# A change to a kernel

A Trainium2 kernel in raw Bass. Each change is traced through the code before it is run; then its result is given, and at the end why.

## The inputs

From the reference program:

~~~python
D_MODEL = 1024
BATCH = 1
SEQ = 512
DEPTH = 2
N_MIXERS = 2
EPS = 1e-6
M_HEADS = 8
M_QK_DIM = D_MODEL // (2 * M_HEADS)
M_V_DIM = D_MODEL // M_HEADS
M_CHUNK = 64
GATE_CAP = 15.0
M_IN = 2 * M_HEADS * M_QK_DIM + M_HEADS * M_V_DIM + D_MODEL + 2 * M_HEADS
A_HEAD_DIM = 64
A_Q_HEADS = D_MODEL // A_HEAD_DIM
A_KV_HEADS = 2
A_GROUP = A_Q_HEADS // A_KV_HEADS
WINDOW = 128
A_BLOCK = 128
A_IN = (A_Q_HEADS + 2 * A_KV_HEADS) * A_HEAD_DIM
D_FF = int(math.ceil(8 * D_MODEL / 3 / 128)) * 128
CONV_W = 3
N_MLSTM_LAYERS = (DEPTH + 1) // 2
N_ATTN_LAYERS = DEPTH // 2
kernel_name = "hybrid_mlstm_swa_sink_convffn"
_drawn_inputs = setup_inputs
def setup_inputs(seed: int = 0) -> dict:
    key = jax.random.key(seed)
    ks = jax.random.split(key, 24)
    nrm = lambda k, shape, s: jax.random.normal(k, shape, jnp.float32) * s
    LM, LA = N_MLSTM_LAYERS, N_ATTN_LAYERS
    f_bias = jnp.broadcast_to(jnp.linspace(3.0, 6.0, M_HEADS), (LM, M_HEADS)) + nrm(ks[2], (LM, M_HEADS), 0.1)
    i_bias = nrm(ks[3], (LM, M_HEADS), 0.1)
    gain = lambda k: 1.0 + nrm(k, (DEPTH, D_MODEL), 0.02)
    return {
        "x": nrm(ks[0], (BATCH, SEQ, D_MODEL), 1.0),
        "m_w_in": nrm(ks[1], (LM, D_MODEL, M_IN), D_MODEL ** -0.5),
        "m_gate_bias": jnp.stack([i_bias, f_bias], axis=1),
        "m_head_norm": 1.0 + nrm(ks[4], (LM, M_HEADS * M_V_DIM), 0.02),
        "m_w_out": nrm(ks[5], (LM, M_HEADS * M_V_DIM, D_MODEL), (M_HEADS * M_V_DIM) ** -0.5),
        "a_w_in": nrm(ks[6], (LA, D_MODEL, A_IN), D_MODEL ** -0.5),
        "a_b_in": nrm(ks[7], (LA, A_IN), 0.02),
        "a_sinks": nrm(ks[8], (LA, A_Q_HEADS), 0.5),
        "a_w_out": nrm(ks[9], (LA, A_Q_HEADS * A_HEAD_DIM, D_MODEL), (A_Q_HEADS * A_HEAD_DIM) ** -0.5),
        "a_b_out": nrm(ks[10], (LA, D_MODEL), 0.02),
        "norm_mix_pre": gain(ks[11]),
        "norm_mix_post": gain(ks[12]),
        "norm_ffn_pre": gain(ks[13]),
        "norm_ffn_post": gain(ks[14]),
        "f_w_up": nrm(ks[15], (DEPTH, D_MODEL, 2 * D_FF), D_MODEL ** -0.5),
        "f_conv_w": nrm(ks[16], (DEPTH, CONV_W, D_FF), CONV_W ** -0.5),
        "f_conv_b": nrm(ks[17], (DEPTH, D_FF), 0.02),
        "f_w_down": nrm(ks[18], (DEPTH, D_FF, D_MODEL), D_FF ** -0.5),
    }
def setup_inputs(seed=0):
    import zlib
    import numpy as np
    out = dict(_drawn_inputs(seed))
    spreads = {}
    factors = {'m_head_norm': 2.68, 'a_sinks': 7.666, 'norm_ffn_post': 3.2, 'f_conv_b': 3.316}
    for name, (base, spread) in spreads.items():
        noise = np.random.default_rng([zlib.crc32(name.encode()), seed]).standard_normal(out[name].shape)
        drawn = base * np.exp(spread * noise) if base else spread * noise
        out[name] = __import__('jax').numpy.asarray(drawn.astype(out[name].dtype))
    for name, factor in factors.items():
        out[name] = (out[name] * factor).astype(out[name].dtype)
    return out
~~~

## The kernel

This version passes the check below. Parts that the changes do not touch are left out, as marked.

~~~python
from contextlib import ExitStack
import concourse.bass as bass
from concourse import mybir
F32 = mybir.dt.float32
F32R = mybir.dt.float32r
BF16 = mybir.dt.bfloat16
ALU = mybir.AluOpType
ACT = mybir.ActivationFunctionType
P = 128
EPS = 1e-6
GATE_CAP = 15.0
MASKED = -1.0e30
# ... lines 13 to 15 left out
def trunk(nc, x, x_turned, columns, m_w_in, m_gate_bias, m_w_out, a_w_in, a_sinks, a_w_out,
          a_b_out, norm_mix_pre, norm_mix_post, norm_ffn_pre, norm_ffn_post, f_w_up, f_w_down, out):
    S, D = x.shape[1], x.shape[2]
    NB = S // P
    KT = D // P
    FF = f_w_down.shape[1]
    FT = FF // P
    MH = m_gate_bias.shape[2]
    DK, DV = D // (2 * MH), D // MH
    DH = 64
    QH = a_sinks.shape[1]
    KVH = (a_w_in.shape[2] // DH - QH) // 2
    HALF = 512
    ROWS = 2 * MH
    NS = 2 * NB
    HG = MH // 2
    AG = 4
    ASTEPS = QH // AG
    assert NB == 4 and KT == 8 and FT == 22 and MH == 8 and DV == P and DK == 64 and KVH == 2
    QK_UNITS, V_UNITS, O_UNITS = 2 * MH * DK // P, MH * DV * D // (P * D), D // P
# ... lines 36 to 38 left out
    G_V = 1 + QK_UNITS
    G_O = G_V + V_UNITS
    G_MOUT = G_O + O_UNITS
# ... lines 42 to 66 left out
        return counted(max(users, default=-1))
    def counted(g):
        return g + 1 + CREDIT
    with ExitStack() as ctx:
        def sb(name, shape, dt=F32):
            return ctx.enter_context(nc.sbuf_tensor(name, shape, dt))
        def sem(name):
            return ctx.enter_context(nc.semaphore(name))
        ps = ctx.enter_context(nc.psum_tensor("ps", [P, 8, HALF], F32))
# ... lines 76 to 83 left out
        arena = sb("arena", [P, 64 * 256 + 40])
        KB = 256
        ident = sb("ident", [P, P])
        causal = sb("causal", [P, P])
        ones = sb("ones", [P, 1])
# ... lines 89 to 94 stand in the diff
        VECS = 2 * 4 * FT + MH + A_UNITS
        vecs = sb("vecs", [P, VECS])
        g_col = sb("g_col", [P, KT])
        rs_col = sb("rs_col", [P, NB])
        u_all = [g[:].rearrange("p (h t) -> p h t", h=MH) for g in (g_post, g_pre)]
# ... lines 100 to 102 left out
        gate_b = sb("gate_b", [P, 2])
        hn_half = sb("hn_half", [P, MH])
        gt = sb("gt", [P, NB, 4, MH])
# ... lines 106 to 112 stand in the diff
        sink = sb("sink", [P, QH])
        asm = sb("asm", [P, 2, 6, AG])
        DV1 = DV + 1
        V = NB * MH * DV1
        v_tok = arena[:, 0:V].rearrange("p (c h v) -> p c h v", c=NB, h=MH)
        o_sig = arena[:, V:V + 16 * KB].rearrange("p (k t) -> p k t", k=KT)
        rows = arena[0:MH, V:V + 16 * KB].rearrange("p (r t) -> p r t", r=8)
        zrow = rows[:, 5]
        Q = V + 16 * KB
        qk_t = arena[:, Q:Q + 16 * KB].rearrange("p (k t) -> p k t", k=QK_UNITS)
        gated = arena[:, Q:Q + 4 * KB].rearrange("p (k t) -> p k t", k=KT)
# ... lines 124 to 133 stand in the diff
        va = arena[:, 20 * KB:22 * KB].rearrange("p (c f) -> p c f", c=NB)
        sc = arena[:, 22 * KB:30 * KB].rearrange("p (b j k) -> p b j k", b=2, j=AG)
        p_t = arena[:, 30 * KB:46 * KB].rearrange("p (b j k) -> p b j k", b=4, j=AG)
        b_out = arena[:, 60 * KB:64 * KB]
        hid = arena[:, 0:44 * KB].rearrange("p (f t) -> p f t", f=FT)
        cv = arena[:, 44 * KB:48 * KB].rearrange("p (b t) -> p b t", b=2)
        tmp = arena[:, 48 * KB:52 * KB]
        zn = arena[:, 52 * KB:60 * KB].rearrange("p (b f) -> p b f", b=2)
# ... lines 142 to 148 stand in the diff
        gate_sum = arena[0:40, Q + 7 * HALF:Q + 8 * HALF]
        hid_pair = [[w[:, 2, j * HALF:(j + 1) * HALF] for w in (w_hi, w_lo)] for j in range(2)]
        raw_in = [sem(f"raw_in{i}") for i in range(4)]
        w_hi_done, w_lo_done, w_used = sem("w_hi_done"), sem("w_lo_done"), sem("w_used")
        x_in = [sem(f"x_in{i}") for i in range(NB)]
        gain_in = sem("gain_in")
        vec_in, const_in, bout_in = sem("vec_in"), sem("const_in"), sem("bout_in")
        xt_in = [sem(f"xt_in{i}") for i in range(1 + KT // 2)]
        g_col_in, w_first_in, wg_in = sem("g_col_in"), sem("w_first_in"), sem("wg_in")
        first_hi, even_hi, even_lo = sem("first_hi"), sem("even_hi"), sem("even_lo")
        x_hi, x_lo, x_sq, sum_done = sem("x_hi"), sem("x_lo"), sem("x_sq"), sem("sum_done")
        ss_mm, rs_done, os_done, oh_mm = sem("ss_mm"), sem("rs_done"), sem("os_done"), sem("oh_mm")
        out_done = sem("out_done")
        half_sq, half_bias, yg_done = sem("half_sq"), sem("half_bias"), sem("yg_done")
        pool_done = sem("pool_done")
        act_chain, dve_chain = sem("act_chain"), sem("dve_chain")
        y_done, rs_post, rs_pre = sem("y_done"), sem("rs_post"), sem("rs_pre")
        yb_done, h_done = sem("yb_done"), sem("h_done")
        zn_done, zt_done, z_hi, z_lo = sem("zn_done"), sem("zt_done"), sem("z_hi"), sem("z_lo")
        cv0, cv1, cv2 = (sem(n) for n in ("cv0", "cv1", "cv2"))
        silu_done, hid_done = sem("silu_done"), sem("hid_done")
# ... lines 170 to 175 stand in the diff
        row_ready = sem("row_ready")
        row_act = sem("row_act")
        e_raw, e_exp, st_mm, w_done, n_mm, num_done, c_done, sq_done = (
            sem(n) for n in ("e_raw", "e_exp", "st_mm", "w_done", "n_mm", "num_done",
                             "c_done", "sq_done"))
        o_tanh, o_done = sem("o_tanh"), sem("o_done")
        fac_dve, fac_act = sem("fac_dve"), sem("fac_act")
        hs_done, ht_mm, gated_done, op_hi, op_lo = (
            sem(n) for n in ("hs_done", "ht_mm", "gated_done", "op_hi", "op_lo"))
        va_mm, va_done, s_mm, mx_done, p_done, pt_mm, pt_done, pv_mm, o_hi, o_lo = (
            sem(n) for n in ("va_mm", "va_done", "s_mm", "mx_done", "p_done", "pt_mm", "pt_done",
                             "pv_mm", "o_hi", "o_lo"))
        pn_done = sem("pn_done")
        qb_mm = sem("qb_mm")
        t_mm, t_hi, t_lo, inv_done = sem("t_mm"), sem("t_hi"), sem("t_lo"), sem("inv_done")
# ... lines 191 to 196 left out
        def products(n):
            last = [G_MOUT + KT, G_DOWN[0] + FT, G_AOUT + KT, G_DOWN[1] + FT][n // NB] - 1
            return (w_used, counted(last)) if n % NB == NB - 1 else (y_done, n - n // NB + 1)
# ... lines 200 to 209 left out
                    ("pre", NB - 1), ("turn", NB - 1, 0), ("turn", NB - 1, 1)]
        AT_STEPS = NB * ASTEPS
        WORK = [[w for w in block_work(s) if w[1] >= 0] for s in range(AT_STEPS + 1)]
# ... lines 213 to 221 stand in the diff
        def a_bank(n):
            return (0, 1, 2, 3, 2, 3, 5, 6, 7, 5)[n]
        def pair(s, j):
# ... lines 225 to 232 left out
        def _(sp):
# ... lines 234 to 237 left out
            def load_free(g):
                last = [q for q in range(g) if SLOT[q] % 4 == SLOT[g] % 4 and DMAS[q]]
                if last:
                    sp.wait_ge(w_lo_done, counted(last[-1]))
            def gains(post, pre):
                if post is not None:
                    nc.sync.dma_start(g_post[:], post.partition_broadcast(P)).then_inc(gain_in, 16)
                if pre is not None:
                    nc.sync.dma_start(g_pre[:], pre.partition_broadcast(P)).then_inc(gain_in, 16)
# ... lines 247 to 260 left out
            sp.wait_ge(pool_done, 1)
# ... lines 262 to 267 left out
            nc.sync.dma_start(sink[:], a_sinks[0].partition_broadcast(P)).then_inc(const_in, 16)
            nc.sync.dma_start(vecs[:], columns[:, KT:]).then_inc(vec_in, 16)
            for n in range(FIRST, QK_UNITS):
                g = g_qk(n)
# ... lines 272 to 279 stand in the diff
                load_free(G_V + n)
                load(G_V + n, w_k[:, 2 * kp:2 * kp + 2, VC + half * HALF:VC + (half + 1) * HALF],
                     raw[:, SLOT[G_V + n] % 4].rearrange("p (k c) -> p k c", k=2))
            OC = VC + MH * DV
            for n in range(O_UNITS):
                load_free(G_O + n)
                load(G_O + n, w_k[:, :, OC + n * P:OC + (n + 1) * P],
                     raw[:, SLOT[G_O + n] % 4].rearrange("p (k c) -> p k c", k=KT))
# ... lines 288 to 297 stand in the diff
                for j in range(4):
                    load_free(up + j)
                    tile = FT * (j % 2) + j // 2
                    load(up + j, w_up[:, :, tile * P:(tile + 1) * P],
                         raw[:, j].rearrange("p (k c) -> p k c", k=KT))
                with sp.Fori(1, FT // 2) as i:
                    for j in range(4):
                        sp.wait_ge(w_lo_done, i * 4 + counted(up + j - 4))
# ... lines 306 to 311 left out
                with sp.Fori(1, (FT - TAIL) // 2) as i:
                    for j in range(2):
                        sp.wait_ge(w_lo_done, i * 2 + counted(down + j - 2))
# ... lines 315 to 320 left out
            sp.wait_ge(zn_done, NB)
# ... lines 322 to 348 left out
            for b in range(NB):
                for half in range(2 if b == NB - 1 else 1):
                    hs = slice(half * HALF, (half + 1) * HALF) if b == NB - 1 else slice(0, D)
                    sp.wait_ge(h_done, 3 * NB + b + half + 1)
                    nc.sync.dma_start(out[0, b * P:(b + 1) * P, hs], h[:, b, hs]).then_inc(out_done, 16)
            sp.wait_ge(out_done, 16 * (NB + 1))
        @block.gpsimd
        def _(pool):
            nc.gpsimd.memset(ones[:], 1.0).then_inc(w_used, CREDIT)
# ... lines 358 to 374 left out
            nc.gpsimd.tensor_scalar(hn_half[:], head_norm, 0.5, None, ALU.mult).then_inc(pool_done, 1)
# ... lines 376 to 379 left out
            pool.wait_ge(row_ready, 2)
            nc.gpsimd.dma_start(u_dram.ap().rearrange("c h t -> h c t"),
                                u_rows[:].rearrange("h (c t) -> h c t", t=P)).then_inc(u_out, 16)
# ... lines 383 to 397 stand in the diff
                pool.wait_ge(w_lo_done, counted(G_AIN + n - 1))
                nc.gpsimd.tensor_tensor(w_lo[:, s], raw[:, s % 4], w_hi[:, s].bitcast(F32),
                                        ALU.subtract).then_inc(w_lo_done, 1)
            for s in range(AT_STEPS):
                b, lo = s % 2, P if s < ASTEPS else 0
                pool.wait_ge(inv_done, s + 1)
                nc.gpsimd.tensor_tensor(sc[:, b, :, lo:], sc[:, b, :, lo:],
                                        asm[:, b, 5].unsqueeze(2).to_broadcast([P, AG, 2 * P - lo]),
                                        ALU.mult).then_inc(pn_done, 1)
        @block.scalar
        def _(act):
            chain = [0]
            def link(ins):
                chain[0] += 1
                ins.then_inc(act_chain, 1)
                act.wait_ge(act_chain, chain[0])
            def split_hi(g):
                s = SLOT[g]
                act.wait_ge(raw_in[s % 4], landed(g))
                act.wait_ge(w_used, freed(g))
                nc.scalar.copy(w_hi[:, s], raw[:, s % 4]).then_inc(w_hi_done, 1)
# ... lines 419 to 423 left out
            def norm_post(n, b, bank, biased=False):
# ... lines 425 to 427 left out
                else:
                    act.wait_ge(*products(n))
# ... lines 430 to 448 left out
            for k in range(KT):
                m, cols = k // 2, slice(k % 2 * HALF, (k % 2 + 1) * HALF)
# ... lines 451 to 467 left out
            nc.scalar.activation(rs_row, rs_row, ACT.Exp, scale=-0.5).then_inc(rs_done, 1)
            link(nc.scalar.activation(rs_col[:], ps[:, 7, 0:NB], ACT.Ln, scale=1.0 / D, bias=eps_col[:, 0:1]))
            nc.scalar.activation(rs_col[:], rs_col[:], ACT.Exp, scale=-0.5).then_inc(rs_done, 1)
# ... lines 471 to 478 left out
            nc.scalar.activation(rows[:, 2], rows[:, 1], ACT.Ln, scale=1.0, bias=1.0)\
                .then_inc(row_act, 1)
            nc.scalar.preload_act_table_set(EXP_TANH_SET)
            act.wait_ge(row_ready, 2)
            for c in range(NB):
                cs = slice(c * P, (c + 1) * P)
                nc.scalar.activation(rows[:, 5, cs], rows[:, 4, cs], ACT.Exp,
                                     bias=u_rows[:, (c + 1) * P - 1:(c + 1) * P])
                nc.scalar.activation(rows[:, 6, cs], u_rows[:, cs], ACT.Exp,
                                     bias=decay[:, 0, c:c + 1])
            nc.scalar.activation(decay[:, 2], decay[:, 1], ACT.Exp)
# ... lines 490 to 499 stand in the diff
            for n in range(V_UNITS + 1):
                split_hi(G_V + n)
            act.wait_ge(gt_done, 1)
            def gated_hi(c, half):
                act.wait_ge(gated_done, 2 * c + half + 1)
                ks = slice(4 * half, 4 * half + 4)
                nc.scalar.copy(act_hi[:, ks, c * P:(c + 1) * P], gated[:, ks]).then_inc(op_hi, 1)
            def rms_heads(n, cols):
                act.wait_ge(fac_dve, n)
                link(nc.scalar.activation(fac[:, 1, cols], fac[:, 1, cols], ACT.Ln, scale=1.0 / DV,
# ... lines 510 to 544 stand in the diff
            for k in range(6, KT):
                split_hi(G_MOUT + k)
            for half in range(2):
# ... lines 548 to 566 left out
            def ffn(l):
                up, down = G_UP[l], G_DOWN[l]
                def hi_pair(i, t):
                    for q in range(2):
# ... lines 571 to 573 left out
                        act.wait_ge(w_used, i * 4 + counted(g - 4))
                        nc.scalar.copy(w_hi[:, 4 + s], raw[:, s]).then_inc(w_hi_done, 1)
                def conv(i, t):
                    f = i * 2 + t
                    act.wait_ge(w_used, i * 4 + counted(up + 2 * t))
                    nc.scalar.activation(cv[:, t], ps[:, 2 * t], ACT.Identity,
                                         scale=taps[l][:, 2, bass.ds(f, 1)],
# ... lines 581 to 650 left out
            def probs(s):
                b, blk = s % 2, s // ASTEPS
                lo = P if blk == 0 else 0
# ... lines 654 to 658 left out
            def turned(s):
                b, blk = s % 4, s // ASTEPS
                act.wait_ge(pt_mm, s + 1)
                lo = P if blk == 0 else 0
# ... lines 663 to 714 left out
        def _(dve):
            chain = [0]
            def link(ins):
                chain[0] += 1
                ins.then_inc(dve_chain, 1)
                dve.wait_ge(dve_chain, chain[0])
            def split_lo(g):
                s = SLOT[g]
                dve.wait_ge(w_hi_done, g + 1)
                nc.vector.tensor_tensor(w_lo[:, s], raw[:, s % 4], w_hi[:, s].bitcast(F32),
                                        ALU.subtract).then_inc(w_lo_done, 1)
# ... lines 726 to 761 left out
            for k in range(KT):
                m, cols = k // 2, slice(k % 2 * HALF, (k % 2 + 1) * HALF)
# ... lines 764 to 771 left out
                if k >= 1:
                    if k >= 2:
                        dve.wait_ge(sum_done, k - 1)
                    nc.vector.tensor_tensor(sq_sum, sq_sum, sq_new[:, k % 2], ALU.add).then_inc(sum_done, 1)
# ... lines 776 to 784 left out
            dve.wait_ge(w_used, counted(G_GATE))
            link(nc.vector.tensor_copy(gate_lo, ps[64:104, 5]))
            link(nc.vector.tensor_tensor(gate_sum, ps[0:40, 5], gate_lo, ALU.add))
            dve.wait_ge(rs_done, 1)
# ... lines 789 to 795 stand in the diff
            link(nc.vector.tensor_scalar(rows[:, 0], rows[:, 0], GATE_CAP, None, ALU.mult))
            link(nc.vector.tensor_scalar(rows[:, 1], rows[:, 2], -1.0, None, ALU.mult))
            link(nc.vector.tensor_tensor_scan(rows[:, 3], rows[:, 1], rows[:, 0], 0.0, ALU.add, ALU.max))
            for c in range(NB):
                cs = slice(c * P, (c + 1) * P)
# ... lines 801 to 814 left out
            dve.wait_ge(row_act, 2)
            dve.wait_ge(pool_done, 8)
            nc.vector.tensor_tensor(dsel[:], decay[:, 2].unsqueeze(1).to_broadcast([MH, MH, NB]),
                                    ident[0:MH, 0:MH].unsqueeze(2).to_broadcast([MH, MH, NB]),
                                    ALU.mult).then_inc(dsel_done, 1)
            dve.wait_ge(tr_mm, 1)
            link(nc.vector.tensor_copy(gt[:].rearrange("p c q h -> p (c q h)"), ps[:, 0, 0:NB * 4 * MH]))
# ... lines 822 to 831 stand in the diff
                                        ps[:, 4 + b].rearrange("p (h v) -> p h v", v=DV),
                                        rs_col[:, b:b + 1], None, ALU.mult).then_inc(v_done, 1)
            for n in range(2, V_UNITS):
# ... lines 835 to 848 left out
            dve.wait_ge(gt_done, 1)
            for b in range(NB):
                if b == 1:
                    split_lo(G_O)
                copy_v(1, b)
            def scale_o(s, ready, lo=0, hi=S):
# ... lines 855 to 908 stand in the diff
                link(nc.vector.reciprocal(fac[:, 0, cols], dm[:, c0:c1].rearrange("p c h -> p (c h)")))
                link(nc.vector.tensor_tensor(fac[:, 2, cols], fac[:, 0, cols], fac[:, 0, cols], ALU.mult))
                nc.vector.tensor_tensor(fac[:, 1, cols], fac[:, 2, cols],
                                        s2[:, c0:c1].rearrange("p c h -> p (c h)"),
                                        ALU.mult).then_inc(fac_dve, 1)
            def finish_factors(n, c0, c1):
                cols = slice(c0 * MH, c1 * MH)
                dve.wait_ge(fac_act, n)
                link(nc.vector.tensor_tensor(fac[:, 0, cols], fac[:, 0, cols], fac[:, 1, cols], ALU.mult))
            def scale_heads(c):
                hv = v_tok[:, c, :, 0:DV]
                f = fac[:, 0, c * MH:(c + 1) * MH].unsqueeze(2).to_broadcast([P, MH, DV])
                nc.vector.tensor_tensor(hv, hv, f, ALU.mult).then_inc(hs_done, 1)
            def gate_heads(c, half):
# ... lines 923 to 927 left out
                nc.vector.tensor_tensor(gated[:, ks], ps[:, 2 * (c % 2) + half]
                                        .rearrange("p (k t) -> p k t", t=P),
                                        o_sig[:, ks, c * P:(c + 1) * P], ALU.mult).then_inc(gated_done, 1)
            def gated_lo(c, half):
                dve.wait_ge(op_hi, 2 * c + half + 1)
                ks = slice(4 * half, 4 * half + 4)
                nc.vector.tensor_tensor(act_lo[:, ks, c * P:(c + 1) * P], gated[:, ks],
# ... lines 935 to 961 stand in the diff
            gate_heads(0, 1)
            scale_o(NS - 1, (w_used, counted(G_O + NS - 1)), S // 2, S)
            split_lo(G_MOUT + 3)
# ... lines 965 to 1001 left out
            def ffn(l):
# ... lines 1003 to 1029 left out
                def lo_hid(n):
                    dve.wait_ge(hid_hi, l * FT + n + 1)
                    j = n - (FT - TAIL)
                    hi, lo = (act_hi[:, j], act_lo[:, j]) if j >= 0 else hid_pair[n]
# ... lines 1034 to 1114 left out
            def masked_max(s):
                b, blk = s % 2, s // ASTEPS
                lo = P if blk == 0 else 0
# ... lines 1118 to 1120 left out
                for j in range(AG):
                    _, t, g = pair(s, j)
# ... lines 1123 to 1201 left out
        def _(pe):
# ... lines 1203 to 1221 left out
            def first_units(k):
                m, cols = k // 2, k % 2 * HALF
                pe.wait_ge(x_hi, k + 1)
                pe.wait_ge(*rounded(k))
                for n in range(FIRST):
                    cs = slice(cols + n * P, cols + (n + 1) * P)
                    nc.tensor.matmul(ps[:, n], w_hi[:, m, cs], act_hi[:, k], start=(k == 0), stop=False)
                pe.wait_ge(x_lo, k + 1)
                for n in range(FIRST):
                    cs = slice(cols + n * P, cols + (n + 1) * P)
                    nc.tensor.matmul(ps[:, n], w_hi[:, m, cs], act_lo[:, k], start=False, stop=False)
                pe.wait_ge(*((even_lo, m + 1) if k % 2 == 0 else (w_lo_done, counted(m))))
                for n in range(FIRST):
                    cs = slice(cols + n * P, cols + (n + 1) * P)
# ... lines 1236 to 1261 left out
            def v_unit(n):
# ... lines 1263 to 1283 left out
                ins.then_inc(w_used, 1)
            v_unit(0)
            pe.wait_ge(row_act, 2)
# ... lines 1287 to 1296 left out
            for n in range(2, V_UNITS):
                c = n - 2
                if c < NB:
                    if c >= 2:
                        pe.wait_ge(kw_done, c - 1)
                    else:
                        pe.wait_ge(pj_used, QK_UNITS)
                    for t in range(HG):
                        ins = nc.tensor.transpose(ps[:, 1 + c % 2, t * P:(t + 1) * P],
# ... lines 1306 to 1350 stand in the diff
                    ins = nc.tensor.transpose(ps[:, bank + k // 4, (k % 4) * P:(k % 4 + 1) * P],
                                              v_tok[:, c, k, 0:DV], ident[:])
                ins.then_inc(ht_mm, 1)
            pe.wait_ge(kw_done, NB)
            pe.wait_ge(gt_done, 1)
            keys(0)
            pe.wait_ge(v_done, 2 * NB)
            for s in range(NS):
                g = G_O + s
                pe.wait_ge(w_lo_done, counted(g))
                if s >= 2:
# ... lines 1362 to 1371 stand in the diff
                cs = slice(c * P, (c + 1) * P)
                for k in ks:
                    s = SLOT[g0 + k]
                    for half in range(2):
                        hs = slice(half * HALF, (half + 1) * HALF)
# ... lines 1377 to 1381 left out
                    if last:
                        ins.then_inc(w_used, 1)
                if not last and k == KT - 1:
                    ins.then_inc(y_done, 1)
            def out_block(c, bank, ks):
                for k in ks:
                    pe.wait_ge(op_lo, 2 * c + k // 4 + 1)
                    pe.wait_ge(w_lo_done, counted(G_MOUT + k))
                    out_part(c, bank, G_MOUT, [k], c == NB - 1)
            for c in range(NB):
# ... lines 1392 to 1395 left out
                bank = 4 + 2 * (c % 2)
# ... lines 1397 to 1403 left out
            def ffn(l, blocks_done, turn_last):
# ... lines 1405 to 1421 left out
                def down_part(s, pair, b, half, start, stop):
                    bs = slice(b * P, (b + 1) * P)
                    hs = slice(half * HALF, (half + 1) * HALF)
                    dst = ps[:, 2 * b + half]
                    hi, lo = pair
# ... lines 1427 to 1496 left out
            def scores(s):
# ... lines 1498 to 1501 left out
                lo = P if blk == 0 else 0
                for j in range(AG):
                    _, t, g = pair(s, j)
                    pr = slice(g * DH, (g + 1) * DH)
# ... lines 1506 to 1610 left out
def kernel(**inputs):
# ... lines 1612 to 1617 left out
    for name in _INS:
        a = np.ascontiguousarray(inputs[name])
        arrays[f"in_{name}"] = a
        args.append(nc.dram_tensor(f"in_{name}", a.shape, mybir.dt.from_np(a.dtype),
                                   kind="ExternalInput").ap())
# ... lines 1623 to 1627 left out
~~~

## The check

Each version is built for the chip and then run in the instruction-level simulator with its race detector on. The run must end, and the outputs must be finite and agree with the reference within bounds. A version can fail by a data race, a semaphore race, a deadlock, NaN or inf, wrong values, a read of memory that it has not written, or a refusal by the build. The simulator fills memory that was never written with NaN and refuses most reads of bytes that still belong to an earlier tile. The race detector takes semaphore waits and drains, with what follows from them, as order. Queue order serves between TensorE's matmuls and transposes, except in the row-tile case below; on another engine it does not order a compute instruction's write after an earlier compute instruction's read, whatever the distance. It also counts as data races, when nothing orders them, two engines on one PSUM bank and 32-partition quadrant, reads included; two matmuls from different row tiles of one tiling mode into one bank and quadrant; and two Pool instructions in which different Q7 cores both read or both write the same 16 partitions, the cores being counted from each operand's start partition. A wait on an engine's compute instruction covers its earlier compute instructions. Most reads of SBUF or PSUM bytes last written under another tensor's name are refused, padding included.

## Change 1, to the kernel above

~~~diff
--- before.py
+++ after.py
@@ -89,6 +89,7 @@
         band = sb("band", [P, 2 * P])
         u_rows = sb("u_rows", [MH, S])
         u_dram = nc.dram_tensor("u_dram", [NB, MH, P], F32, kind="Internal")
+        s_dram = nc.dram_tensor("s_dram", [MH, S], F32, kind="Internal")
         junk = sb("junk", [P, HG, P], BF16)
         stat = sb("stat", [P, 2, 4])
         eps_col = sb("eps_col", [P, 1])
@@ -106,7 +107,7 @@
         dm = sb("dm", [P, NB, MH])
         s2 = sb("s2", [P, NB, MH])
         fac = sb("fac", [P, 3, NB * MH])
-        dtmp = sb("dtmp", [P, HG])
+        dtmp = sb("dtmp", [P, MH])
         decay_own = sb("decay_own", [P, HG, NB])
         decay = sb("decay", [MH, 3, NB])
         dsel = sb("dsel", [MH, MH, NB])
@@ -124,10 +125,11 @@
         K = Q + 16 * KB
         kw = arena[:, K:K + 8 * KB].rearrange("p (c f) -> p c f", c=NB)
         E = K + 8 * KB
-        ew = arena[:, E:E + 4 * KB].rearrange("p (b t q) -> p b t q", b=2, t=HG)
+        ew = arena[:, E:E + 8 * KB].rearrange("p (b h q) -> p b h q", b=2, h=MH)
         I = E + 4 * KB
-        itmp = arena[:, I:I + HG * DV1].rearrange("p (t q) -> p t q", t=HG)
-        C = arena[:, I + HG * DV1:I + 2 * HG * DV1].rearrange("p (t q) -> p t q", t=HG)
+        h_flat = h[:].rearrange("p b f -> p (b f)")
+        s_all = h_flat[:, D:D + HG * 3 * P].rearrange("p (t q) -> p t q", t=HG)
+        C = h_flat[:, D + HG * 3 * P:D + HG * 3 * P + HG * DV1].rearrange("p (t q) -> p t q", t=HG)
         q_t = arena[:, 0:16 * KB].rearrange("p (k t) -> p k t", k=KT)
         k_t = arena[:, 16 * KB:18 * KB]
         v_t = arena[:, 18 * KB:20 * KB]
@@ -142,7 +144,7 @@
         wg = arena[:, I:I + 2 * 32 * KT].rearrange("p (k c) -> p k c", k=KT)
         wg_pack = w_hi[:, 7].rearrange("p (k c) -> p k c", k=KT)
         x_t = h[:].rearrange("p b (j t) -> p (b j) t", t=S)
-        rs_row = h[:, NB - 1, 0:S]
+        rs_row = h[:, NB - 1, S:]
         sq_sum = arena[:, K:K + S]
         sq_new = arena[:, K + S:K + 3 * S].rearrange("p (b t) -> p b t", b=2)
         gate_lo = arena[0:40, Q + 6 * HALF:Q + 7 * HALF]
@@ -170,6 +172,7 @@
         hid_hi, hid_lo = sem("hid_hi"), sem("hid_lo")
         pj_used = sem("pj_used")
         u_out, u_in = sem("u_out"), [sem(f"u_in{i}") for i in range(2)]
+        s_out, s_in, qs_done = sem("s_out"), sem("s_in"), sem("qs_done")
         tr_mm, gt_done, dsel_done, dec_mm, kt_mm, kw_done = (
             sem(n) for n in ("tr_mm", "gt_done", "dsel_done", "dec_mm", "kt_mm", "kw_done"))
         v_mm, v_done = sem("v_mm"), sem("v_done")
@@ -213,9 +216,9 @@
         TURNS = [w for ws in WORK for w in ws if w[0] == "turn"]
         def turn_bank(n):
             return 5 - (n % 2 if n >= len(TURNS) - 4 else 0)
-        def four(s):
-            return [(s % 2 * 2 + t, g, 4 * (s % 2) + 2 * t + g) for t in range(2) for g in range(2)]
-        INTRA, INTER = (2, 5), (3, 4)
+        PAIRS = [(t, g, 2 * t + g) for t in range(HG) for g in range(2)]
+        def out_at(t, g):
+            return 2 + 2 * (t // 2) + g, slice(t % 2 * DV1, (t % 2 + 1) * DV1)
         STATE = slice(2 * DV1, 3 * DV1)
         def qk_bank(n):
             return n if n < FIRST else (6, 7, 1, 2)[n - FIRST]
@@ -272,8 +275,7 @@
                 load_free(g)
                 load(g, w_k[:, :, n * P:(n + 1) * P], raw[:, SLOT[g] % 4].rearrange("p (k c) -> p k c", k=KT))
             sp.wait_ge(sum_done, KT - 1)
-            for b in range(NB - 1):
-                nc.sync.dma_start(h[:, b], x[0, b * P:(b + 1) * P]).then_inc(x_in[b], 16)
+            nc.sync.dma_start(h[:, 0], x[0, 0:P]).then_inc(x_in[0], 16)
             VC = 2 * MH * DK
             for n in range(V_UNITS):
                 half, kp = n // 4, n % 4
@@ -288,10 +290,11 @@
             for k in range(KT):
                 load_free(G_MOUT + k)
                 load(G_MOUT + k, m_w_out[0, k * P:(k + 1) * P])
-            sp.wait_ge(e_raw, NS)
+            sp.wait_ge(e_raw, NB)
             gains(norm_mix_post[0], norm_ffn_pre[0])
             sp.wait_ge(os_done, O_UNITS + 1)
-            nc.sync.dma_start(h[:, NB - 1], x[0, (NB - 1) * P:]).then_inc(x_in[NB - 1], 16)
+            for b in range(1, NB):
+                nc.sync.dma_start(h[:, b], x[0, b * P:(b + 1) * P]).then_inc(x_in[b], 16)
             def ffn_loads(l):
                 up, down = G_UP[l], G_DOWN[l]
                 w_up = f_w_up[l].rearrange("(k p) n -> p k n", p=P)
@@ -383,15 +386,29 @@
             pool.wait_ge(u_out, 16)
             for c in range(2):
                 u_everywhere(c)
+            pool.wait_ge(row_act, 2)
+            nc.gpsimd.dma_start(s_dram.ap(), rows[:, 6]).then_inc(s_out, 16)
+            pool.wait_ge(s_out, 16)
+            for g in range(2):
+                nc.gpsimd.dma_start(s_all[g * DK:(g + 1) * DK], s_dram.ap()
+                                    .rearrange("(t g) q -> g t q", g=2)[g][:, P:].partition_broadcast(DK))\
+                    .then_inc(s_in, 16)
+            pool.wait_ge(s_in, 32)
             for n in range(O_UNITS):
                 if n in (2, 4):
-                    pool.wait_ge(e_raw, n)
+                    pool.wait_ge(e_raw, n // 2)
                     u_everywhere(n // 2 + 1)
                 for half in range(2 if n == O_UNITS - 1 else 1):
                     ts = slice(half * S // 2, (half + 1) * S // 2) if n == O_UNITS - 1 else slice(0, S)
                     pool.wait_ge(o_tanh, n + half + 1)
                     nc.gpsimd.tensor_scalar(o_sig[:, n, ts], o_sig[:, n, ts], hn_half[:, n:n + 1],
                                             hn_half[:, n:n + 1], ALU.mult, ALU.add).then_inc(o_done, 1)
+                if n in (1, 3, 5):
+                    c = n // 2 + 1
+                    pool.wait_ge(st_mm, c + 1)
+                    q_c = qk_t[:, 0:HG, c * P:(c + 1) * P]
+                    nc.gpsimd.tensor_tensor(q_c, q_c, s_all[:, :, (c - 1) * P:c * P], ALU.mult)\
+                        .then_inc(qs_done, 1)
             for n in range(2, 4):
                 s = SLOT[G_AIN + n]
                 pool.wait_ge(w_hi_done, G_AIN + n + 1)
@@ -490,10 +507,10 @@
             nc.scalar.activation(rows[:, 7], rows[:, 3], ACT.Exp, scale=-1.0).then_inc(row_act, 1)
             def squares(s):
                 c = s // 2
-                act.wait_ge(num_done, s + 1)
+                act.wait_ge(num_done, s // 2 + 1)
                 if s >= 1:
                     act.wait_ge(sq_done, s)
-                for n, (_, _, hd) in enumerate(four(s)):
+                for n, hd in enumerate(range(4 * (s % 2), 4 * (s % 2) + 4)):
                     ins = nc.scalar.activation(junk[:, n], v_tok[:, c, hd, 0:DV],
                                                ACT.Square, accum_out=s2[:, c, hd:hd + 1])
                 ins.then_inc(sq_done, 1)
@@ -510,35 +527,42 @@
                                           bias=eps_col[:, 0:1]))
                 nc.scalar.activation(fac[:, 1, cols], fac[:, 1, cols], ACT.Exp, scale=-0.5)\
                     .then_inc(fac_act, 1)
-            for s in range(NS):
-                act.wait_ge(e_raw, s + 1)
-                nc.scalar.activation(ew[:, s % 2], ew[:, s % 2], ACT.Exp).then_inc(e_exp, 1)
-                if s < NS - 1:
-                    split_hi(G_O + s + 1)
-                if s == NS - 2:
+            def exponents(c):
+                act.wait_ge(e_raw, c + 1)
+                nc.scalar.activation(ew[:, c % 2], ew[:, c % 2], ACT.Exp).then_inc(e_exp, 1)
+            def tanh_o(n, count, lo=0, hi=S):
+                act.wait_ge(os_done, count)
+                nc.scalar.activation(o_sig[:, n, lo:hi], o_sig[:, n, lo:hi], ACT.Tanh, scale=0.5)\
+                    .then_inc(o_tanh, 1)
+            exponents(0)
+            for c in range(NB):
+                split_hi(G_O + 2 * c + 1)
+                if c >= 1:
+                    squares(2 * c - 2)
+                tanh_o(2 * c, 2 * c + 1)
+                if c < NB - 1:
+                    exponents(c + 1)
+                    split_hi(G_O + 2 * c + 2)
+                else:
                     for k in range(2):
                         split_hi(G_MOUT + k)
-                if s == NS - 1:
-                    for k in range(2, 4):
-                        split_hi(G_MOUT + k)
-                    squares(s - 1)
-                    act.wait_ge(os_done, s + 1)
-                    nc.scalar.activation(o_sig[:, s, 0:S // 2], o_sig[:, s, 0:S // 2], ACT.Tanh, scale=0.5)\
-                        .then_inc(o_tanh, 1)
-                    gated_hi(0, 0)
-                if s == NS - 3:
+                if c >= 1:
+                    squares(2 * c - 1)
+                if c < NB - 1:
+                    tanh_o(2 * c + 1, 2 * c + 2)
+                if c == NB - 2:
                     nc.scalar.preload_act_table_set(LN_EXP_SET)
                     rms_heads(1, slice(0, 2 * MH))
                     nc.scalar.preload_act_table_set(EXP_TANH_SET)
-                lo = S // 2 if s == NS - 1 else 0
-                act.wait_ge(os_done, s + (2 if lo else 1))
-                nc.scalar.activation(o_sig[:, s, lo:], o_sig[:, s, lo:], ACT.Tanh, scale=0.5)\
-                    .then_inc(o_tanh, 1)
-                if 1 <= s < NS - 1:
-                    squares(s - 1)
+            tanh_o(NS - 1, NS, 0, S // 2)
+            for k in range(2, 4):
+                split_hi(G_MOUT + k)
+            gated_hi(0, 0)
+            tanh_o(NS - 1, NS + 1, S // 2, S)
             nc.scalar.preload_act_table_set(LN_EXP_SET)
             split_hi(G_MOUT + 4)
             gated_hi(0, 1)
+            squares(NS - 2)
             squares(NS - 1)
             split_hi(G_MOUT + 5)
             rms_heads(2, slice(2 * MH, NB * MH))
@@ -789,7 +813,12 @@
             nc.vector.tensor_tensor(gate_sum, gate_sum, rs_row[0:40], ALU.mult).then_inc(row_ready, 1)
             def copy_qk(n):
                 dve.wait_ge(w_used, counted(g_qk(max(n, FIRST - 1))))
-                nc.vector.tensor_tensor(qk_t[:, n], ps[:, qk_bank(n)], rs_row, ALU.mult).then_inc(pj_used, 1)
+                if n < HG:
+                    ins = nc.vector.scalar_tensor_tensor(qk_t[:, n], ps[:, qk_bank(n)], DK ** -0.5, rs_row,
+                                                         ALU.mult, ALU.mult)
+                else:
+                    ins = nc.vector.tensor_tensor(qk_t[:, n], ps[:, qk_bank(n)], rs_row, ALU.mult)
+                ins.then_inc(pj_used, 1)
             for n in range(FIRST):
                 copy_qk(n)
             dve.wait_ge(row_act, 1)
@@ -822,10 +851,9 @@
             dve.wait_ge(dec_mm, 1)
             for g in range(2):
                 pr = slice(g * DK, (g + 1) * DK)
-                nc.vector.tensor_copy(decay_own[pr], ps[pr, 3, 0:MH * NB]
-                                      .rearrange("p (t g c) -> p t g c", g=2, c=NB)[:, :, g])
-            nc.vector.tensor_scalar(gt[:, :, 2], gt[:, :, 2], DK ** -0.5, None, ALU.mult)\
-                .then_inc(gt_done, 1)
+                ins = nc.vector.tensor_copy(decay_own[pr], ps[pr, 3, 0:MH * NB]
+                                            .rearrange("p (t g c) -> p t g c", g=2, c=NB)[:, :, g])
+            ins.then_inc(gt_done, 1)
             def copy_v(half, b):
                 dve.wait_ge(*values(half, b))
                 nc.vector.tensor_scalar(v_tok[:, b, 4 * half:4 * half + 4, 0:DV],
@@ -855,54 +883,41 @@
                 dve.wait_ge(*ready)
                 nc.vector.tensor_tensor(o_sig[:, s, lo:hi], ps[:, 6 + s % 2, lo:hi], rs_row[:, lo:hi],
                                         ALU.mult).then_inc(os_done, 1)
-            def weights(s):
-                c = s // 2
+            def weights(c):
                 dve.wait_ge(u_in[c % 2], 16 * (c // 2 + 1))
-                for t, g, hd in four(s):
+                for t, g, hd in PAIRS:
                     ins = nc.vector.scalar_tensor_tensor(
-                        ew[:, s % 2, 2 * g + t % 2], u_all[c % 2][:, hd], gt[:, c, 0, hd:hd + 1],
+                        ew[:, c % 2, HG * g + t], u_all[c % 2][:, hd], gt[:, c, 0, hd:hd + 1],
                         causal[:], ALU.add, ALU.min)
                 ins.then_inc(e_raw, 1)
-            def weigh(s):
-                dve.wait_ge(e_exp, s + 1)
-                dve.wait_ge(st_mm, s + 1)
-                e = ew[:, s % 2].rearrange("p (g t) q -> p g (t q)", g=2)
-                nc.vector.scalar_tensor_tensor(e, ps[:, 0:2, 0:2 * P], DK ** -0.5, e, ALU.mult,
-                                               ALU.mult).then_inc(w_done, 1)
-            def state(s):
-                c, own = s // 2, slice(2 * (s % 2), 2 * (s % 2) + 2)
+            def weigh(c):
+                dve.wait_ge(e_exp, c + 1)
+                dve.wait_ge(st_mm, c + 1)
+                e = ew[:, c % 2].rearrange("p (g t) q -> p g (t q)", g=2)
+                nc.vector.tensor_tensor(e, ps[:, 0:2], e, ALU.mult).then_inc(w_done, 1)
+            def state(c):
                 if c == NB - 1:
                     return
-                dve.wait_ge(n_mm, s + 1)
-                new = ps[:, INTRA[0]:INTRA[1] + 1:INTRA[1] - INTRA[0], STATE]
+                dve.wait_ge(n_mm, c + 1)
+                new = ps[:, 2:2 + HG, STATE]
                 if c == 0:
-                    ins = nc.vector.tensor_copy(C[:, own], new)
+                    ins = nc.vector.tensor_copy(C, new)
                 else:
-                    dec = decay_own[:, own, c].unsqueeze(2).to_broadcast([P, 2, DV1])
-                    link(nc.vector.tensor_tensor(C[:, own], C[:, own], dec, ALU.mult))
-                    ins = nc.vector.tensor_tensor(C[:, own], C[:, own], new, ALU.add)
+                    dec = decay_own[:, :, c].unsqueeze(2).to_broadcast([P, HG, DV1])
+                    link(nc.vector.tensor_tensor(C, C, dec, ALU.mult))
+                    ins = nc.vector.tensor_tensor(C, C, new, ALU.add)
                 ins.then_inc(c_done, 1)
-            def outputs(s):
-                c, hs = s // 2, slice(4 * (s % 2), 4 * (s % 2) + 4)
-                def products(banks):
-                    return ps[:, banks[0]:banks[1] + 1:banks[1] - banks[0], 0:2 * DV1]\
-                        .rearrange("p g (t v) -> p g t v", v=DV1)
-                dve.wait_ge(n_mm, s + 1)
-                out = v_tok[:, c, hs].rearrange("p (t g) v -> p g t v", g=2)
-                scaled = itmp[:].rearrange("p (g t) v -> p g t v", g=2)
-                if c > 0:
-                    s_inter = gt[:, c, 2, hs].rearrange("p (t g) -> p g t", g=2)
-                    link(nc.vector.tensor_tensor(scaled, products(INTER),
-                                                 s_inter.unsqueeze(3).to_broadcast([P, 2, 2, DV1]),
-                                                 ALU.mult))
-                    ins = nc.vector.tensor_tensor(out, products(INTRA), scaled, ALU.add)
-                else:
-                    ins = nc.vector.tensor_copy(out, products(INTRA))
+            def outputs(c):
+                dve.wait_ge(n_mm, c + 1)
+                for a in range(2):
+                    ins = nc.vector.tensor_copy(
+                        v_tok[:, c, 4 * a:4 * a + 4].rearrange("p (b g) v -> p g b v", g=2),
+                        ps[:, 2 + 2 * a:4 + 2 * a, 0:2 * DV1].rearrange("p g (b v) -> p g b v", v=DV1))
                 ins.then_inc(num_done, 1)
-                dve.wait_ge(num_done, s + 1)
-                den = v_tok[:, c, hs, DV]
+                dve.wait_ge(num_done, c + 1)
+                den = v_tok[:, c, :, DV]
                 link(nc.vector.scalar_tensor_tensor(dtmp[:], den, -1.0, den, ALU.mult, ALU.max))
-                link(nc.vector.tensor_tensor(dm[:, c, hs], dtmp[:], gt[:, c, 3, hs], ALU.max))
+                link(nc.vector.tensor_tensor(dm[:, c], dtmp[:], gt[:, c, 3], ALU.max))
             def head_factors(c0, c1):
                 cols = slice(c0 * MH, c1 * MH)
                 dve.wait_ge(sq_done, 2 * c1)
@@ -935,27 +950,28 @@
                                         act_hi[:, ks, c * P:(c + 1) * P].bitcast(F32), ALU.subtract)\
                     .then_inc(op_lo, 1)
             weights(0)
-            for s in range(NS):
-                if s >= 1:
-                    outputs(s - 1)
-                    state(s - 1)
-                weigh(s)
-                if s + 1 < NS:
-                    weights(s + 1)
-                    split_lo(G_O + s + 1)
-                if s == NS - 2:
-                    for k in range(2):
-                        split_lo(G_MOUT + k)
-                if s == NS - 3:
+            for c in range(NB):
+                if c >= 1:
+                    outputs(c - 1)
+                    state(c - 1)
+                weigh(c)
+                split_lo(G_O + 2 * c + 1)
+                if c < NB - 1:
+                    weights(c + 1)
+                else:
+                    finish_factors(1, 0, 2)
+                    scale_heads(0)
+                    split_lo(G_MOUT)
+                scale_o(2 * c, (w_used, counted(G_O + 2 * c)))
+                if c < NB - 1:
+                    split_lo(G_O + 2 * c + 2)
+                    scale_o(2 * c + 1, (w_used, counted(G_O + 2 * c + 1)))
+                if c == NB - 2:
                     head_factors(0, 2)
-                if s < NS - 1:
-                    scale_o(s, (w_used, counted(G_O + s)))
-                else:
-                    scale_o(s, (oh_mm, 1), 0, S // 2)
-            finish_factors(1, 0, 2)
-            scale_heads(0)
+            scale_o(NS - 1, (oh_mm, 1), 0, S // 2)
+            split_lo(G_MOUT + 1)
             split_lo(G_MOUT + 2)
-            outputs(NS - 1)
+            outputs(NB - 1)
             gate_heads(0, 0)
             scale_heads(1)
             gated_lo(0, 0)
@@ -1306,45 +1322,43 @@
                                                   qk_t[:, HG + t, c * P:(c + 1) * P], ident[:])
                     ins.then_inc(kt_mm, 1)
                 v_unit(n)
-            def keys(s):
-                cs = slice(s // 2 * P, (s // 2 + 1) * P)
-                if s >= 1:
-                    pe.wait_ge(w_done, s)
-                for t, g, hd in four(s):
+            def keys(c):
+                cs = slice(c * P, (c + 1) * P)
+                if c >= 1:
+                    pe.wait_ge(w_done, c)
+                for t, g, hd in PAIRS:
                     pr = slice(g * DK, (g + 1) * DK)
-                    ins = nc.tensor.matmul(ps[:, g, (t % 2) * P:(t % 2 + 1) * P], qk_t[pr, HG + t, cs],
-                                           qk_t[pr, t, cs], start=True, stop=True)
+                    ins = nc.tensor.matmul(ps[:, g, t * P:(t + 1) * P], qk_t[pr, HG + t, cs], qk_t[pr, t, cs],
+                                           start=True, stop=True)
                 ins.then_inc(st_mm, 1)
-            def combine(s):
-                c = s // 2
+            def combine(c):
                 cs = slice(c * P, (c + 1) * P)
-                if s >= 1:
-                    pe.wait_ge(num_done, s)
-                    k = min(s, NS - 2)
-                    pe.wait_ge(c_done, k)
                 if c > 0:
-                    for t, g, hd in four(s):
+                    pe.wait_ge(num_done, c)
+                    pe.wait_ge(c_done, c)
+                    pe.wait_ge(qs_done, c)
+                    for t, g, hd in PAIRS:
                         pr = slice(g * DK, (g + 1) * DK)
-                        nc.tensor.matmul(ps[:, INTER[g], (t % 2) * DV1:(t % 2 + 1) * DV1],
-                                         qk_t[pr, t, cs], C[pr, t], start=True, stop=True)
-                if s < NS - 1:
-                    keys(s + 1)
+                        bank, cols = out_at(t, g)
+                        nc.tensor.matmul(ps[:, bank, cols], qk_t[pr, t, cs], C[pr, t], start=(t % 2 == 0),
+                                         stop=False)
                 if c < NB - 1:
-                    for t, g, hd in four(s):
+                    keys(c + 1)
+                    for t, g, hd in PAIRS:
                         pr = slice(g * DK, (g + 1) * DK)
-                        nc.tensor.matmul(ps[pr, INTRA[t % 2], STATE], kw[:, c, hd * DK:(hd + 1) * DK],
-                                         v_tok[:, c, hd], start=True, stop=True)
-                pe.wait_ge(w_done, s + 1)
-                for t, g, hd in four(s):
-                    ins = nc.tensor.matmul(ps[:, INTRA[g], (t % 2) * DV1:(t % 2 + 1) * DV1],
-                                           ew[:, s % 2, 2 * g + t % 2], v_tok[:, c, hd],
-                                           start=True, stop=True)
+                        nc.tensor.matmul(ps[pr, 2 + t, STATE], kw[:, c, hd * DK:(hd + 1) * DK],
+                                         v_tok[:, c, hd], start=(c == 0), stop=False)
+                pe.wait_ge(w_done, c + 1)
+                for t, g, hd in PAIRS:
+                    bank, cols = out_at(t, g)
+                    ins = nc.tensor.matmul(ps[:, bank, cols], ew[:, c % 2, HG * g + t], v_tok[:, c, hd],
+                                           start=False, stop=(t % 2 == 1))
                 ins.then_inc(n_mm, 1)
             def turn_heads(c):
                 bank = 2 * (c % 2)
                 pe.wait_ge(hs_done, c + 1)
                 if c == 1:
-                    pe.wait_ge(num_done, NS)
+                    pe.wait_ge(num_done, NB)
                 if c >= 2:
                     pe.wait_ge(gated_done, 2 * (c - 1))
                 for k in range(KT):
@@ -1362,10 +1376,11 @@
                     pe.wait_ge(os_done, s - 1)
                 if s < NS - 1:
                     project(SLOT[g], 6 + s % 2).then_inc(w_used, 1)
-                    combine(s)
+                    if s % 2:
+                        combine(s // 2)
                 else:
                     project(SLOT[g], 6 + s % 2, 0, S // 2).then_inc(oh_mm, 1)
-                    combine(s)
+                    combine(NB - 1)
                     turn_heads(0)
                     project(SLOT[g], 6 + s % 2, S // 2, S).then_inc(w_used, 1)
             def out_part(c, bank, g0, ks, last):
~~~

### Trace

1. Hunks in order.
 - A new DRAM tensor `s_dram`; `dtmp` widens to MH.
 - `ew` becomes [2, 8, 128] at E; `itmp` goes; `C` and new `s_all` move into `h`; `rs_row` moves to `h[:, 3, 512:]`.
 - New semaphores `s_out`, `s_in`, `qs_done`; `PAIRS` and `out_at` replace `four`, `INTRA`, `INTER` (banks 2 to 5).
 - SP: only `h[:, 0]` loads early, blocks 1 to 3 after `os_done` 9; the `e_raw` wait becomes NB.
 - Pool: row 6 of `rows` goes through `s_dram` into `s_all`; `qk_t` queries are multiplied in place.
 - ACT: the loop over 8 steps becomes a loop over 4 chunks, with `exponents`, `tanh_o`, `squares` and `split_hi` reordered.
 - DVE: queries are scaled by DK^-0.5 in `copy_qk`, `gt_done` moves, and `weights`, `weigh`, `state`, `outputs` and the main loop go per chunk.
 - PE: `keys` and `combine` go per chunk, and the inter-chunk product accumulates into the intra-chunk banks.

2. Layout. V = 4·8·129 = 4128, Q = 8224, K = 12320, E = 14368. `ew` ends at 16416, inside the arena's 16424 columns. In `h`, `s_all` is 1024..2560, `C` is 2560..3076, and `rs_row` is 3584..4096, so the three are disjoint. `h[:, 0]` is 0..1024 and touches none of them.

3. Does `rs_row` overwrite `x_t[:, 7]` too early? It now lies on the last turned block. The DVE sum for k = 7 gives `sum_done` 7, and the printed SP wait `sp.wait_ge(sum_done, KT - 1)` treats it as the end of those reads. ACT's exact wait before its first `rs_row` write is left out. No fault is shown.

4. Late `h` loads. They wait for `os_done` 9: seven whole `scale_o` calls and two halves. The ninth waits for the second half of project 7, issued on PE after `combine(3)`, which reads `C` and waits `qs_done` 3. The readers of `C`, `s_all` and `rs_row` are therefore finished. This closes.

5. `s_dram`. Pool waits `row_act` 2, after ACT's writes of `rows[:, 6]`, then `s_out` 16 before reading back and `s_in` 32 before use. Head 2t+g lands on partitions g·64.., matching `qk_t[pr, t]`. Row 6 shares bytes with `o_sig[:, 6]`, but `scale_o(6)` needs project 6, which follows `combine(2)` and its `qs_done` 2. This closes.

6. In-place queries. For c = 1, 2, 3 Pool waits `st_mm` c+1, so `keys(c)` has read the unscaled-by-state queries. `combine(c)` waits `qs_done` c before the product with `C`. Both operands are in SBUF, legal for Pool.

7. PSUM bits. For c = 0 the state products start with `start=True` on partitions 0..63 and 64..127 of banks 2 to 5. The Trainium skill's PSUM page says that clears the bits of the whole bank over those quadrants. The intra products with `start=False` then overwrite. For c ≥ 1 the product with t = 0 clears banks 2 and 3, and t = 2 clears 4 and 5; t = 1 and 3 find clear bits and overwrite, as does the state product. The intra products then add. Row tile g = 0 writes banks 2 and 4 and g = 1 writes 3 and 5, so different row tiles do not share a bank. This closes.

8. Waits for chunk 0. DVE: `weights(0)`, `weigh(0)`, `split_lo(G_O+1)`, `weights(1)`, `scale_o(0)`, `split_lo(G_O+2)`, `scale_o(1)`. ACT: `exponents(0)`, `split_hi(G_O+1)`, `tanh_o(0, 1)`, `exponents(1)`, `split_hi(G_O+2)`, `tanh_o(1, 2)`. `split_lo(G_O+2)` needs an ACT copy that stands behind `os_done` 1, and `scale_o(0)` precedes it on DVE. `os_done` ends at 2. No cycle.

9. Waits for chunks 1 and 2. In chunk 1, `weights(2)` needs Pool's `u_everywhere(2)`, behind `o_tanh` 2, `st_mm` 2 and `e_raw` 1, all given in chunk 0 or by `combine(0)`. `split_lo(G_O+3)` pairs with ACT's first item of the chunk. In chunk 2, `weights(3)` needs Pool past n = 3, that is `o_tanh` 4 and `st_mm` 3 from `combine(1)`. `head_factors(0, 2)` waits `sq_done` 4, given by `squares(3)` after `num_done` 2. After chunk 2 `os_done` is 6, and `fac_act` 1 follows.

10. Chunk 3: does the order of DVE and ACT agree? DVE runs `outputs(2)`, `state(2)`, `weigh(3)`, `split_lo(G_O+7)`, `finish_factors(1, 0, 2)`, `scale_heads(0)`, then `split_lo(G_MOUT)`, and only then `scale_o(2 * c, (w_used, counted(G_O + 2 * c)))` with 2c = 6. ACT runs `split_hi(G_O+7)`, `squares(4)`, `tanh_o(2 * c, 2 * c + 1)`, that is `tanh_o(6, 7)`, and only then `split_hi(G_MOUT + k)` for k = 0, 1.

11. The numbers. `split_lo(G_MOUT)` executes `dve.wait_ge(w_hi_done, g + 1)`, so it needs G_MOUT + 1. G_MOUT = G_O + 8, and ACT has by then split units up to G_O + 7, so `w_hi_done` is G_MOUT. The missing increment is ACT's `split_hi(G_MOUT)`. ACT stands before it at `act.wait_ge(os_done, count)` with count 7. The `os_done` increments come from `scale_o`: six calls so far, units 0 to 5. The seventh is `scale_o(6)`, behind `split_lo(G_MOUT)` on DVE.

12. Can another increment break the cycle? `os_done` must total 9 for SP's `O_UNITS + 1`, and the nine printed `scale_o` calls supply exactly that. `w_hi_done` is compared with g + 1 without CREDIT everywhere printed, so it is one per unit. Waits on DVE and ACT sit in their in-order streams, so nothing later passes them. In the removed loop, ACT split G_MOUT and G_MOUT+1 at s = 6 before that step's `Tanh`, which kept the two streams compatible. For G_MOUT the new order reverses this on ACT alone.

13. What else stands there? PE at s = 6 can finish project 6, whose inputs exist, so `scale_o(6)` lacks only DVE's progress. PE then stops at s = 7, where `os_done` 6 is met, until it needs values that DVE cannot give.

14. Weighing. The PSUM accumulation, the aliases in `h` and the Pool scaling close on printed waits. The cycle between DVE's `split_lo(G_MOUT)` and ACT's `tanh_o(6, 7)` depends on no timing and arises on every schedule, before any output is written. The forecast is a deadlock in chunk 3.

Verdict before the run: it deadlocks (chance of passing: 3 in 100).

### Result

The version deadlocked.

~~~text
DeadlockException: Deadlock detected!
simulate(): machine quiescent with 18 timeline(s) still parked — deadlock:
  core 0 I-120: parked on SemWait { wait: SyncWait { sync_type: semaphore, id: 105, ant_name: Some("w_lo_done"), wait_mode: sem_ge_imm, wait_value: Some(30), wait_reg: None }, receive_overhead_ns: 0 }
  core 0 I-1803: parked on SemWait { wait: SyncWait { sync_type: semaphore, id: 104, ant_name: Some("w_hi_done"), wait_mode: sem_ge_imm, wait_value: Some(26), wait_reg: None }, receive_overhead_ns: 7 }
  core 0 I-3549: parked on SemWait { wait: SyncWait { sync_type: semaphore, id: 186, ant_name: Some("hs_done"), wait_mode: sem_ge_imm, wait_value: Some(2), wait_reg: None }, receive_overhead_ns: 12 }
  core 0 I-470: parked on SemWait { wait: SyncWait { sync_type: semaphore, id: 182, ant_name: Some("o_tanh"), wait_mode: sem_ge_imm, wait_value: Some(7), wait_reg: None }, receive_overhead_ns: 35 }
[cut]
~~~

## Trying a fix

Steps 10 to 12 found it: `w_hi_done` 26 is DVE's `split_lo(G_MOUT)`; `o_tanh` 7 is Pool behind `tanh_o(6, 7)`. `hs_done` 2 shows PE past `turn_heads(0)`, uncovering another slip: project 7's second half may meet DVE's bank 7 read. The log is cut.

~~~diff
--- before.py
+++ after.py
@@ -962,5 +962,4 @@
                     finish_factors(1, 0, 2)
                     scale_heads(0)
-                    split_lo(G_MOUT)
                 scale_o(2 * c, (w_used, counted(G_O + 2 * c)))
                 if c < NB - 1:
@@ -969,4 +968,5 @@
                 if c == NB - 2:
                     head_factors(0, 2)
+            split_lo(G_MOUT)
             scale_o(NS - 1, (oh_mm, 1), 0, S // 2)
             split_lo(G_MOUT + 1)
@@ -1383,4 +1383,5 @@
                     combine(NB - 1)
                     turn_heads(0)
+                    pe.wait_ge(os_done, NS)
                     project(SLOT[g], 6 + s % 2, S // 2, S).then_inc(w_used, 1)
             def out_part(c, bank, g0, ks, last):
~~~

`scale_o(6)` now precedes `split_lo(G_MOUT)`, so `os_done` 7 releases ACT. The early `scale_heads(0)` lost the order of DVE's bank 7 read before project 7's second half; `os_done` 8 restores it. That eighth increment needs only `oh_mm` 1 and the first G_MOUT split, both ahead of the new PE wait. The alias of `rs_row` with the last turned block and other left-out waits remain the risk. Chance of passing: 82 in 100.

The patched version passed the check.

The pass confirms that the three edits together end the deadlock and leave no hazard that the check reports; the patched version was not run on a chip. The patch cures both faults. Neither the move nor `pe.wait_ge(os_done, NS)` was tested alone, so the need for the wait rests on the code. The wait gives up any overlap of project 7's second half with DVE's first-half read, which one PSUM bank forbids anyway.

## Why change 1 failed

The deciding rule, from the code and the strict FIFO that the Trainium skill's PSUM page gives for the ScalarE and VectorE queues, is that work queued behind a blocked instruction cannot meet another engine's wait until that instruction is released. Two engines that each hold the other's missing increment behind their own wait never go on. In the passing kernel ACT split G_MOUT before the s = 6 Tanh, so DVE's early `split_lo` was met. A chip would hang too.

The second fault has its own rule: accesses by two engines to one PSUM bank and quadrant, reads included, have to be ordered one way or the other, even at different columns. Before the change, DVE ran `scale_o(NS - 1, ...)` for the first half before `scale_heads(0)`, so PE's wait for `hs_done` 1 in `turn_heads(0)` covered the read of bank 7. The change put `scale_heads(0)` first, and that wait no longer did. `os_done` 8 is the increment of the read itself.

The trace in hindsight. The forecast was right. Steps 10 and 11 decided it. Step 13's "PE then stops at s = 7" is false: no printed wait of s = 7 holds it, since `hs_done` 1 is given before DVE's blocked split, and `hs_done` 2 belongs to `turn_heads(1)`, beyond s = 7. The trace missed the second hazard, on bank 7. The deadlock came before that read, so the hazard was not run; the patched version has the new wait. Step 3 rests on left-out lines for ACT's wait before `rs_row`, though the later pass under the same check shows no race there. Step 14's "close on printed waits" therefore goes too far for `rs_row`.

To carry over. When per-step loops on two in-order engines are merged and reordered, list the waits and increments of both in the new order for every trip, above all those with a branch of their own such as the last. For each moved producer, check which later accesses, in PSUM or elsewhere, relied on its increment to cover the work that stood before it.
